# A change to a kernel

A Trainium2 kernel in raw Bass. Each change is traced through the code before it is run; then its result is given, and at the end why.

## The inputs

From the reference program:

~~~python
D_MODEL = 1024
BATCH = 1
SEQ = 256
DEPTH = 1
EPS = 1e-6
GRID_W = 64
D_MIX = D_MODEL
GLA_HEADS = 4
GLA_DK = 64
GLA_DV = 128
GLA_KEY_WIDTH = GLA_HEADS * GLA_DK
GLA_WIDTH = GLA_HEADS * GLA_DV
GLA_GATE_RANK = 16
GLA_GATE_NORM = 16.0
GLA_CHUNK = 64
ATT_HEADS = 8
ATT_KV_HEADS = 2
ATT_HEAD_DIM = 64
ATT_WIDTH = ATT_HEADS * ATT_HEAD_DIM
ATT_KV_WIDTH = ATT_KV_HEADS * ATT_HEAD_DIM
Q_BLOCK = 128
ROPE_THETA = 10000.0
N_GROUPS = 8
EXPERTS_PER_GROUP = 8
N_EXPERTS = N_GROUPS * EXPERTS_PER_GROUP
TOP_K = 2
D_EXPERT = 512
MOE_BLOCK = 128
IN_SIZES = (GLA_KEY_WIDTH, GLA_KEY_WIDTH, GLA_WIDTH, GLA_WIDTH,
            GLA_GATE_RANK, GLA_GATE_RANK,
            ATT_WIDTH, ATT_KV_WIDTH, ATT_KV_WIDTH)
D_IN = 2336
N_MEM = 256
NORM_EPS = 1e-6
NEG_INF = -1e30
MIX_WIDTH = D_MODEL
MOBA_WIDTH = MIX_WIDTH // 2
RET_WIDTH = MIX_WIDTH - MOBA_WIDTH
MOBA_HEAD_DIM = 64
MOBA_HEADS = MOBA_WIDTH // MOBA_HEAD_DIM
MOBA_BLOCK = 256
MOBA_TOPK = 3
MOBA_Q_BLOCK = 32
def setup_inputs(seed=0):
    out = dict(first_inputs(seed))
    for name, value in second_inputs(seed + 1).items():
        if name != "x":
            out[name + "_2"] = value
    return out
def setup_inputs(seed=0):
    import zlib
    import numpy as np
    out = dict(_drawn_inputs(seed))
    spreads = {}
    factors = {'gla_up_fwd_bias': 2.936,
     'gla_out_gain': 3.78,
     'q_norm_gain': 2.859,
     'k_norm_gain': 2.768,
     'b_group': 4.863,
     'b_expert': 5.897,
     'att_out_gain': 4.025,
     'norm2_gain': 2.816}
    for name, (base, spread) in spreads.items():
        noise = np.random.default_rng([zlib.crc32(name.encode()), seed]).standard_normal(out[name].shape)
        drawn = base * np.exp(spread * noise) if base else spread * noise
        out[name] = __import__('jax').numpy.asarray(drawn.astype(out[name].dtype))
    for name, factor in factors.items():
        out[name] = (out[name] * factor).astype(out[name].dtype)
    return out
~~~

## The kernel

This version passes the check below. Parts that the changes do not touch are left out, as marked.

~~~python
from contextlib import ExitStack
import numpy as np
import concourse.bass as bass
from concourse import mybir
F32 = mybir.dt.float32
I32 = mybir.dt.int32
ALU = mybir.AluOpType
ACT = mybir.ActivationFunctionType
AX = mybir.AxisListType
P = 128
SEQ, D = 256, 1024
TT = SEQ // P
KD = D // P
EPS = 1e-6
GLA_H, GLA_DK, GLA_DV, GLA_CHUNK, GLA_RANK = 4, 64, 128, 64, 16
GATE_NORM = 16.0
GQA_H, GQA_KV, HD = 8, 2, 64
NG, EPG, NE, F_EXP = 8, 8, 64, 512
D_IN = 2336
# ... lines 20 to 26 stand in the diff
KF = D_FF // P
GU_COLS = 256
N_GU = D_FF // GU_COLS
RING, SLOT = 6, 4096
TOK = 32
BATCH = 4
NB = NE // BATCH
MAX_ROUNDS = SEQ // TOK
NEG = -1e30
# ... lines 36 to 38 left out
PRE_UNITS = 10
GQA_PAIRS = [(0, 2), (1, 3), (4, 6), (5, 7)]
MOE_UNITS = [(part, q) for q in range(BATCH) for part in ("gate", "up", "down")]
assert len(MOE_UNITS) == 2 * RING
def shape_constants():
# ... lines 44 to 47 left out
    half = GLA_CHUNK // 2
# ... lines 49 to 52 left out
    cols = {
# ... lines 54 to 63 left out
        "slot": np.tile(np.arange(TOK), (P, 1)),
# ... lines 65 to 74 left out
    at, n = {}, 0
    for name, a in cols.items():
        at[name] = (n, n + a.shape[1])
        n += a.shape[1]
    c1 = np.concatenate([np.asarray(a, f) for a in cols.values()], 1)
    causal = np.where(t <= s, 0.0, NEG)
# ... lines 81 to 101 left out
def build(nc, t_in, consts, out):
    c1_at, c2_at = consts["c1_at"], consts["c2_at"]
    with ExitStack() as ctx:
# ... lines 105 to 128 left out
        def S(name):
            name = counted.get(name, (name,))[0]
            if name not in sems:
                sems[name] = ctx.enter_context(nc.semaphore(name))
            return sems[name]
        def at(name, value):
            _, base, stride = counted.get(name, (name, 0, 1))
            return S(name), base + stride * value
        ring = sb("ring", RING * SLOT)
        x = sb("x", TT * D).rearrange("p (t d) -> p t d", t=TT)
        xn = sb("xn", TT * D).rearrange("p (t d) -> p t d", t=TT)
        xT_ = sb("xT", KD * SEQ)
        xT = xT_.rearrange("p (k s) -> p k s", k=KD)
        mix_ = sb("mix", TT * D)
        mix = mix_.rearrange("p (t d) -> p t d", t=TT)
        big = sb("big", 6144)
        aux = sb("aux", 7680)
# ... lines 146 to 151 left out
        stat = sb("stat", 128)
# ... lines 153 to 156 left out
        def C2(name, lo=0, hi=None):
            a, b = c2_at[name]
            return c2[:, a + lo:(b if hi is None else a + hi)]
        ident = C1("ident")
        bank = [ctx.enter_context(nc.psum_tensor(f"bank{i}", [P, 512], F32)) for i in range(8)]
# ... lines 162 to 164 left out
        def slot(g):
            return ring[:, (g % RING) * SLOT:(g % RING + 1) * SLOT]
# ... lines 167 to 195 left out
        negmax = stat[:, 64:80]
        esum = stat[:, 80:96]
        ersum = stat[:, 96:112]
# ... lines 199 to 222 left out
        proj2 = big[:, :].rearrange("p (t c) -> p t c", t=TT)
        xn_flat = xn[:, :, :].rearrange("p t d -> p (t d)")
        c_kT = aux[:, 4096:6144].rearrange("p (k s) -> p k s", k=KD)
        c_v = aux[:, 0:2048].rearrange("p (t d) -> p t d", t=TT)
# ... lines 227 to 238 stand in the diff
        rope_tmp = xn_flat.rearrange("p (n t c) -> p n t c", n=4, t=TT)
        ret_o = xn_flat[:, 0:1024].rearrange("p (t c) -> p t c", t=TT)
        ret_g = xn_flat[:, 1024:2048].rearrange("p (t c) -> p t c", t=TT)
        y = mix
        c_qT = big[:, 0:2048].rearrange("p (k s) -> p k s", k=KD)
        ffT = big[:, 0:KF * SEQ].rearrange("p (k s) -> p k s", k=KF)
        ff_e = xn_flat[:, 0:1024].rearrange("p (i c) -> p i c", i=4)
# ... lines 246 to 252 left out
        G2 = PRE_UNITS + len(MOE_UNITS)
        post = []
# ... lines 255 to 266 left out
        for u in range(N_GU):
            w = t_in["w_gate_up_2"][0]
            post.append(((chunks(w)[:, :, GU_COLS * u:GU_COLS * (u + 1)],
                          chunks(w)[:, :, D_FF + GU_COLS * u:D_FF + GU_COLS * (u + 1)]),
                         lambda s: s.rearrange("p (k w c) -> p k w c", k=KD, w=2), "gu_mm", 2 * u + 2))
        FF_PARTS = [(0, 8), (8, 16), (16, 22)]
        for half in range(2):
# ... lines 274 to 282 stand in the diff
            for t in range(TT):
                sp.dma_start(x[:, t, :], x_rows[:, t, :]).then_inc(S(f"x_in{t}"), 16)
            for g, (c, n) in enumerate(IN_UNITS):
                src = chunks(t_in["w_in"][0])[:, :, c:c + n]
                dst = slot(g)[:, 0:KD * n].rearrange("p (k c) -> p k c", k=KD)
                if g == 0:
                    sp.dma_start(dst[:, 0:4, :], src[:, 0:4, :]).then_inc(S("w1_first"), 16)
                    sp.dma_start(dst[:, 4:8, :], src[:, 4:8, :]).then_inc(S("w1_in0"), 16)
                else:
                    sp.dma_start(dst, src).then_inc(S(f"w1_in{g}"), 16)
            for g in range(RING, PRE_UNITS):
                sp.wait_ge(*at(*slot_read[g - RING]))
                w, u = (t_in["w_out"], OUT_G.index(g)) if g in OUT_G else (t_in["w_ckv_2"], CK_G.index(g))
                sp.dma_start(slot(g).rearrange("p (k c) -> p k c", k=KD), chunks(w[0])[:, :, 512 * u:512 * (u + 1)]
                             ).then_inc(S(f"w1_in{g % RING}"), 16)
            def moe_load(u, expert):
                part, _ = MOE_UNITS[u]
                w = t_in["w_" + part][0, expert].rearrange("e (p k) c -> p (e k c)", p=P)
                sp.dma_start(slot(PRE_UNITS + u), w).then_inc(S(f"moe_in{u % RING}"), 16)
            def moe_slot_free(u, done):
                part, q = MOE_UNITS[u - RING]
                n = done + q + 1 if u >= RING else done - BATCH + q + 1
                sp.wait_ge(*at("moe_d" if part == "down" else "moe_gu", n))
            def experts_of(b, u):
                return bass.ds(b * BATCH + MOE_UNITS[u][1], 1)
            for u in range(RING):
                if PRE_UNITS + u - RING == SCRATCH:
                    sp.wait_ge(*at("gla_o", TT))
                    sp.wait_ge(*at("gqa_pv", len(GQA_PAIRS) * TT))
                    sp.wait_ge(*at("mix_n", TT))
                else:
                    sp.wait_ge(*at(*slot_read[PRE_UNITS + u - RING]))
                moe_load(u, bass.ds(MOE_UNITS[u][1], 1))
            with sp.Fori(0, NB - 1) as b:
# ... lines 317 to 319 left out
                for u in range(RING):
                    moe_slot_free(u, b * BATCH + BATCH)
                    moe_load(u, experts_of(b + 1, u))
            for u in range(RING, 2 * RING):
                moe_slot_free(u, (NB - 1) * BATCH)
                moe_load(u, experts_of(NB - 1, u))
            sp.wait_ge(*at("rounds_ready", 1))
            rounds = sp.value_load(rounds_i[0:1, 0:1], min_val=1, max_val=MAX_ROUNDS)
            with sp.If(rounds > 1):
                with sp.Fori(1, rounds) as c, sp.Fori(0, NB) as b:
                    for u in range(2 * RING):
# ... lines 331 to 349 stand in the diff
            sp.wait_ge(*at("stored", 16 * TT))
        @block.gpsimd
        def _(pool):
            def load(dst, src, name):
                pool.dma_start(dst, src).then_inc(S(name), 16)
# ... lines 355 to 358 left out
            W = GLA_H * GLA_DK
            load(gate_up[0:16, 0:W], t_in["gla_up_fwd"][0], "gateup_in")
# ... lines 361 to 371 left out
            def rstd(name, n, width, col, ready):
                pool.wait_ge(*at(f"{name}_ss", ready))
                pool.tensor_scalar(stat[:, col:col + n], stat[:, col:col + n], 1.0 / width, EPS, ALU.mult,
                                   ALU.add).then_inc(S("pool_chain"), 1)
# ... lines 376 to 410 left out
                rstd_tile("pm", t, 38)
# ... lines 412 to 418 left out
                rstd_tile("pc", t, 50)
# ... lines 420 to 427 left out
        def _(pe):
            def transposes(name, src, t, b0=None):
                if b0 is None:
                    pe.wait_ge(*at(f"{name}_n", t + 1))
                    b0 = 4 + 2 * t
                for k in range(KD):
                    i = pe.transpose(bank[b0 + k // 4][:, (k % 4) * P:(k % 4 + 1) * P],
                                     src[:, t, k * P:(k + 1) * P], ident)
                i.then_inc(S(f"{name}_tp"), 1)
            def wait_T(name, t):
                pe.wait_ge(*at(f"{name}_Ta", t + 1))
                pe.wait_ge(*at(f"{name}_Tv", t + 1))
            def product(name, lhsT, u, t, w, n=512):
                for k in range(KD):
                    i = pe.matmul(bank[(2 * u + t) % 4][:, 0:n], lhsT[:, k, t * P:(t + 1) * P], w[:, k, :],
                                  start=(k == 0), stop=(k == KD - 1))
                i.then_inc(S(f"{name}_mm"), 1)
            def linear(name, T, lhsT, u, w, n=512):
                for t in range(TT):
                    if u == 0:
                        wait_T(T, t)
                    if u >= 2:
# ... lines 450 to 456 stand in the diff
                        for k in range(KD):
                            i = pe.matmul(bank[j0 + jj][:, m * SEQ + lo:m * SEQ + hi],
                                          w[:, k, (2 * jj + m) * P:(2 * jj + m + 1) * P], rhsT[:, k, lo:hi],
                                          start=(k == 0), stop=(k == KD - 1))
                    if hi == SEQ:
                        i.then_inc(S(f"{name}_mm"), 1)
            def attention(pe, name, units, qk, v_of, dv, pr, prT, key_tiles, score_banks, lag, before_third=None):
                NSB, NPR = len(score_banks), pr.shape[1]
                heads = units // TT
                order = [(t, h) for t in range(TT) for h in range(heads)]
# ... lines 467 to 754 left out
            with pe.Fori(0, rounds) as c, pe.Fori(0, NB) as b:
                it = c * NB + b
                def arrive(part, q):
                    u = MOE_UNITS.index((part, q))
                    pe.wait_ge(*at(f"moe_in{u % RING}", it * 32 + 16 * (u // RING + 1)))
# ... lines 760 to 770 left out
                def down(q):
# ... lines 772 to 796 left out
                for q in range(BATCH):
                    hidden_pair(q)
                    down(q)
# ... lines 800 to 802 left out
                for half in range(2):
                    for t in range(TT):
                        n = 2 * half + t
                        if n >= 2:
                            pe.wait_ge(*at("moe_xadd", it * 4 + n))
                        pe.matmul(bank[2 + n % 2][:, :], sel_gateT[:, t * P:(t + 1) * P],
# ... lines 809 to 815 stand in the diff
            def out_linear(name, T, g, next_T):
                for t in range(TT):
                    wait_T(T, t)
                    for u in range(2):
                        if t == 0:
                            post_wait(pe, g + u)
                        if (t, u) == (1, 1):
                            transposes(next_T, xn, 0)
                        product(name, xT, u, t, unit_of(g + u))
            def emptied(name, n):
                for t in range(TT):
                    pe.wait_ge(*at(f"{name}_ev{t}", n))
            pe.wait_ge(*at("moe_x", 1))
            for u in range(2):
                post_linear("cv", "mm", memT, u, u)
# ... lines 831 to 886 stand in the diff
            attention(pe, "cross", 8, lambda h, t: [(c_qT[:, 2 * h + m, t * P:(t + 1) * P], c_kT[:, 2 * h + m, :])
                                                    for m in range(2)],
                      lambda h, t, k: c_v[:, k, h * CROSS_D:(h + 1) * CROSS_D], CROSS_D, probs2, probsT2,
                      lambda t: TT, (2, 3), 1)
            for t in range(TT):
                transposes("cmix", mix, t)
# ... lines 893 to 899 stand in the diff
                                      w[:, k, gu, (j % 2) * P:(j % 2 + 1) * P],
                                      xT[:, k, lo:hi], start=(k == 0), stop=(k == KD - 1))
                if hi == SEQ:
                    i.then_inc(S("gu_mm"), 1)
            wait_T("pf", 0)
            for j in range(4):
                if j % 2 == 0:
                    post_wait(pe, 14 + j // 2)
                hidden(j, 0, P)
                if j == 1:
                    transposes("pf", xn, 1)
            wait_T("pf", 1)
            for j in range(4):
                hidden(j, P, SEQ)
            for j in range(4, KF):
                if j % 2 == 0:
# ... lines 916 to 930 stand in the diff
                    i.then_inc(S("down_mm"), 1)
        @block.scalar
        def _(act):
            A = nc.scalar.activation
            act_chain = [0]
            def link(i):
                i.then_inc(S("act_chain"), 1)
                act_chain[0] += 1
                act.wait_ge(*at("act_chain", act_chain[0]))
            def squares(name, src, col, junk, ready):
# ... lines 941 to 946 left out
            def evac_T(name, gain=None, dst=xT, tiles=range(TT), b0=(4, 6)):
                for t in tiles:
                    act.wait_ge(*at(f"{name}_tp", t + 1))
                    src = bank[b0[t]]
                    if gain is None:
                        i = A(dst[:, 0:4, t * P:(t + 1) * P], src[:, :].rearrange("p (k s) -> p k s", k=4), ACT.Copy)
                    else:
                        for k in range(4):
                            i = A(dst[:, k, t * P:(t + 1) * P], src[:, k * P:(k + 1) * P], ACT.Copy,
                                  scale=col_gain[:, gain, k:k + 1])
                    i.then_inc(S(f"{name}_Ta"), 1)
            def softmax(name, units, pr, key_tiles, score_banks, tile0_out=None):
                heads, NSB, NPR = units // TT, len(score_banks), pr.shape[1]
                for n in range(units):
                    act.wait_ge(*at(f"{name}_nm", n + 1))
                    if n >= NPR:
                        act.wait_ge(*at(f"{name}_ptp", n - NPR + 1))
                    if n == heads + 5 and tile0_out:
                        tile0_out()
                    w = key_tiles(n // heads) * P
                    src = bank[score_banks[n % NSB]][:, 0:w] if name != "moba" else pr[:, n % NPR, 0:w]
                    A(pr[:, n % NPR, 0:w], src, ACT.Exp, bias=negmax[:, n:n + 1],
                      accum_out=esum[:, n:n + 1]).then_inc(S(f"{name}_exp"), 1)
# ... lines 970 to 974 left out
            squares("n1", x, 0, mix, lambda t: act.wait_ge(*at(f"x_in{t}", 16)))
# ... lines 976 to 979 left out
            def in_evac(u):
                c, n = IN_UNITS[u]
                act.wait_ge(*at("in_mm", 2 * u + 1))
                A(proj[:, 0, c:c + n], bank[0][:, 0:n], ACT.Copy, scale=stat[:, 0:1]).then_inc(S("in_ev0"), 1)
# ... lines 984 to 1001 left out
            for i4 in range(4):
# ... lines 1003 to 1005 left out
                A(key_exp[:, i4, :, :], b.rearrange("p (t w c) -> p t w c", t=TT, w=2)[:, :, 0, :], ACT.Exp,
                  scale=-1.0 / GATE_NORM).then_inc(S("sum_exp"), 1)
# ... lines 1008 to 1018 left out
            def gqa_exp(n):
# ... lines 1020 to 1022 left out
                for j, h in enumerate(GQA_PAIRS[n % 4]):
                    c = 8 * (n // 4) + h
                    i = A(probs[:, n % 2, j * SEQ:(j + 1) * SEQ], bank[2 + n % 2][:, j * SEQ:(j + 1) * SEQ], ACT.Exp,
                          bias=negmax[:, c:c + 1], accum_out=esum[:, c:c + 1])
                i.then_inc(S("gqa_exp"), 1)
            def gla_copies(t):
                act.wait_ge(*at("gla_o", t + 1))
                for odd in range(2):
                    src = bank[6 + odd][:, 0:2 * P].rearrange("p (r d) -> p r d", r=2)
                    for dst, f, name in ((o_gla[:, t, :], ACT.Copy, "gla_oc"), (gate_tmp[:, 1, t, :], ACT.Square, "gla_sq")):
                        A(dst.rearrange("p (r o d) -> p r o d", r=2, o=2)[:, :, odd, :], src, f).then_inc(S(name), 1)
# ... lines 1034 to 1047 left out
            for t in range(TT):
                act.wait_ge(*at(f"in_ev{t}", 5))
                A(gla_sg[:, t, :], proj[:, t, C_GG:C_GG + 512], ACT.Silu).then_inc(S("gg_silu"), 1)
# ... lines 1051 to 1057 left out
            for t in range(TT):
# ... lines 1059 to 1062 left out
                A(xn[:, t, :].rearrange("p (k q) -> p q k", k=KD), x[:, t, :].rearrange("p (q k) -> p q k", k=KD), ACT.Copy,
                  scale=stat[:, 4 + t:5 + t]).then_inc(S("n2_n"), 1)
            act.wait_ge(*at("route_d", 1))
            A(rg[1], rg[0], ACT.Exp).then_inc(S("route_e"), 1)
            act.wait_ge(*at("route_d", 2))
            A(rs[6], rs[5], ACT.Exp).then_inc(S("route_e"), 1)
# ... lines 1069 to 1073 left out
            with act.Fori(0, rounds) as c, act.Fori(0, NB) as b:
                it = c * NB + b
                act.wait_ge(*at("moe_selT_tp", it + 1))
                A(sel_gateT, bank[5][:, 0:SEQ], ACT.Copy).then_inc(S("moe_selT"), 1)
# ... lines 1078 to 1081 left out
                for q in range(BATCH):
                    act.wait_ge(*at("moe_gu", it * BATCH + q + 1))
                    A(eg[:, q % 2, :], bank[q % 2][:, 0:P], ACT.Silu).then_inc(S("moe_e"), 1)
                    act.wait_ge(*at("moe_d", it * BATCH + q + 1))
                    for m in range(2):
                        i = A(y_batch[TOK * q:TOK * (q + 1), SEQ * m:SEQ * (m + 1)],
                              bank[6 + q % 2][TOK * m:TOK * (m + 1), 0:SEQ], ACT.Copy)
                    i.then_inc(S("moe_y_a"), 1)
            squares("fin", x, 6, mix, lambda t: act.wait_ge(*at("moe_x", 1)))
            def evac_even(name, n, dst_of, bank_of, scale=1.0):
                for u in range(n):
                    act.wait_ge(*at(f"{name}_mm", 2 * u + 1))
                    A(dst_of(u), bank_of(u), ACT.Copy, scale=scale).then_inc(S(f"{name}_ev0"), 1)
            def two_chunks(dst, j):
                return dst[:, 2 * j:2 * j + 2, :].rearrange("p k s -> p (k s)")
# ... lines 1097 to 1126 stand in the diff
            def y_square(name, of, col, t):
                act.wait_ge(*at(f"{name}_ev{t}", 2))
                square(of, y, col, xn, t)
            def y_and_next(name, of, col, nx, next_col, gain):
                y_half(name, 0)
                for t in range(TT):
                    y_square(name, of, col, t)
                    act.wait_ge(*at(f"{of}_x", t + 1))
                    square(nx, x, next_col, mix, t)
# ... lines 1136 to 1141 left out
            for j in range(KF):
# ... lines 1143 to 1145 left out
                A(ff_e[:, j % 4, :], bank[j % 4][:, 0:SEQ], ACT.Silu).then_inc(S("ff_silu"), 1)
# ... lines 1147 to 1150 left out
        def _(dve):
            V = nc.vector
            dve_chain = [0]
            def link(i):
                i.then_inc(S("dve_chain"), 1)
                dve_chain[0] += 1
                dve.wait_ge(*at("dve_chain", dve_chain[0]))
# ... lines 1158 to 1166 left out
            def evac_T(name, gain=None, dst=xT, tiles=range(TT), b0=(4, 6)):
                for t in tiles:
                    dve.wait_ge(*at(f"{name}_tp", t + 1))
                    src = bank[b0[t] + 1]
# ... lines 1171 to 1176 left out
            def attend(name, units, prT, key_tiles, maximum, lag, output):
                heads = units // TT
                for n in range(units + lag):
                    if n < units:
                        dve.wait_ge(*at(f"{name}_sc", n + 1))
                        maximum(n)
                    if n == heads + lag + 1:
                        output(0)
                    if n >= lag:
                        m = n - lag
                        dve.wait_ge(*at(f"{name}_ptp", m + 1))
                        if m >= 2:
                            dve.wait_ge(*at(f"{name}_pv", m - 1))
                        w = key_tiles(m // heads) * P
                        V.tensor_copy(prT[:, m % 2, 0:w], bank[6 + m % 2][:, 0:w]).then_inc(S(f"{name}_PT"), 1)
                output(1)
            def plain_max(name, score_banks):
                return lambda n: V.tensor_reduce(negmax[:, n:n + 1], bank[score_banks[n % len(score_banks)]][:, 0:SEQ], AX.X, ALU.max,
                                                 negate=True).then_inc(S(f"{name}_nm"), 1)
# ... lines 1196 to 1403 left out
            link(V.tensor_scalar(rounds_f[0:1, 0:7], C1("rounds")[0:1, :], rs[3][0:1, 0:1], 1.0, ALU.is_lt, ALU.add,
                                 accum_out=rounds_f[0:1, 7:8]))
            V.tensor_copy(rounds_i[0:1, 0:1], rounds_f[0:1, 7:8]).then_inc(S("rounds_ready"), 1)
            link(V.tensor_copy(slots_now, C1("slot")))
# ... lines 1408 to 1414 left out
            with dve.Fori(0, rounds) as c:
                with dve.Fori(0, NB) as b:
# ... lines 1417 to 1435 left out
                    V.tensor_tensor(xg[:, 4:8, :], bank[3][:, :].rearrange("p (k s) -> p k s", k=4),
                                    moe_gain[:, 4:8].unsqueeze(2).to_broadcast([P, 4, P]), ALU.mult).then_inc(S("moe_xg_v"), 1)
# ... lines 1438 to 1451 left out
                    for n in range(4):
                        half, t = n // 2, n % 2
                        xs = x[:, t, half * 512:(half + 1) * 512]
                        dve.wait_ge(*at("moe_cmb", it * 4 + n + 1))
                        V.tensor_tensor(xs, xs, bank[2 + n % 2][:, :], ALU.add).then_inc(S("moe_xadd"), 1)
                    assert links[0] == LINKS
                V.tensor_scalar(slots_now, slots_now, float(TOK), None, ALU.add).then_inc(S("moe_round"), 1)
                dve.wait_ge(*at("moe_round", c + 1))
            dve.wait_ge(*at("moe_xadd", rounds * (4 * NB) + 1))
            V.memset(stat[:, 121:122], 0.0).then_inc(S("moe_x"), 1)
            dve.wait_ge(*at("finalgain_in", 16))
            scaled("fin", x, 6, row_gain[:, 1, :], x, "x_final")
            def evac_odd(name, n, dst_of, bank_of, scale=None):
                for u in range(n):
                    dve.wait_ge(*at(f"{name}_mm", 2 * u + 2))
                    if scale is None:
                        i = V.tensor_copy(dst_of(u), bank_of(u))
                    else:
                        i = V.tensor_scalar(dst_of(u), bank_of(u), scale, None, ALU.mult)
                    i.then_inc(S(f"{name}_ev1"), 1)
            def two_chunks(dst, j):
                return dst[:, 2 * j:2 * j + 2, :].rearrange("p k s -> p (k s)")
            scaled("pm", x, 38)
            evac_odd("cv", 2, lambda u: c_v[:, 1, 512 * u:512 * (u + 1)], lambda u: bank[(2 * u + 1) % 4][:, :])
# ... lines 1476 to 1543 stand in the diff
                link(V.scalar_tensor_tensor(y[:, t, :], y[:, t, :], stat[:, col + t:col + t + 1], row_gain[:, row, :],
                                            ALU.mult, ALU.mult))
                V.tensor_tensor(x[:, t, :], x[:, t, :], y[:, t, :], ALU.add).then_inc(S(signal), 1)
# ... lines 1547 to 1599 left out
~~~

## The check

Each version is built for the chip and then run in the instruction-level simulator with its race detector on. The run must end, and the outputs must be finite and agree with the reference within bounds. A version can fail by a data race, a semaphore race, a deadlock, NaN or inf, wrong values, a read of memory that it has not written, or a refusal by the build. The simulator fills memory that was never written with NaN and refuses most reads of bytes that still belong to an earlier tile.

## Change 1, to the kernel above

~~~diff
--- before.py
+++ after.py
@@ -20,7 +20,11 @@
 C_GQ, C_GK, C_GV, C_GG, C_Z, C_AQ, C_AK, C_AV = 0, 256, 512, 1024, 1536, 1568, 2080, 2208
 D_IN2 = 3072
 C_MQ, C_MK, C_MV, C_RQ, C_RK, C_RV, C_RG = 0, 512, 1024, 1536, 1792, 2048, 2560
-IN2_UNITS = [C_MQ, C_MK, C_RQ, C_MV, C_RV, C_RG]
+IN2_UNITS = [C_MQ, C_MK, C_MV, C_RQ, C_RV, C_RG]
+MOBA_GROUPS = [(0, (0, 2, 4, 6)), (0, (1, 3, 5, 7)), (1, (0, 2)), (1, (4, 6)), (1, (1, 3)), (1, (5, 7))]
+POST_SLOTS = (4, 5, 0, 1, 2)
+POST_SCRATCH = 3
+POST_RING = len(POST_SLOTS)
 MOBA_H, RET_H, RET_DK, RET_DV = 8, 4, 64, 128
 CROSS_H, CROSS_D = 4, 256
 D_FF = 2816
@@ -227,12 +231,14 @@
         mem = row_gain
         mem_junk = aux[:, 1024:3072].rearrange("p (t d) -> p t d", t=TT)
         memT = c2[:, :].rearrange("p (k s) -> p k s", k=KD)
-        m_qT = xT_[:, 0:1024].rearrange("p (r s) -> p r s", r=4)
-        m_kT = xT_[:, 1024:2048].rearrange("p (r s) -> p r s", r=4)
+        post_scratch = slot(POST_SCRATCH)
+        m_qT = post_scratch[:, 0:1024].rearrange("p (r s) -> p r s", r=4)
+        m_kT = post_scratch[:, 1024:2048].rearrange("p (r s) -> p r s", r=4)
+        m_probs = post_scratch[:, 2048:3072].rearrange("p (i c) -> p i c", i=2)
+        m_probsT = post_scratch[:, 3072:3584]
         r_qT = aux[:, 2048:2560].rearrange("p (r s) -> p r s", r=2)
         r_kT = aux[:, 2560:3072].rearrange("p (r s) -> p r s", r=2)
         probs2 = aux[:, 3072:3584].rearrange("p (i c) -> p i c", i=2)
-        m_probs = aux[:, 6912:7680].rearrange("p (i c) -> p i c", i=3)
         probsT2 = aux[:, 3584:4096].rearrange("p (i c) -> p i c", i=2)
         r_scores = aux[:, 6144:7680].rearrange("p (h c) -> p h c", h=RET_H)
         r_square = aux[:, 6144:7168].rearrange("p (t c) -> p t c", t=TT)
@@ -274,9 +280,11 @@
             for n, (k0, k1) in enumerate(FF_PARTS):
                 post.append((chunks(t_in["w_down_2"][0])[:, k0:k1, 512 * half:512 * half + 512],
                              lambda s, m=k1 - k0: s[:, 0:512 * m].rearrange("p (k c) -> p k c", k=m),
-                             "down_mm", 2 * TT))
+                             "down_mm", TT * (half + 1)))
+        def post_slot(u):
+            return slot(POST_SLOTS[u % POST_RING])
         def post_wait(eng, u):
-            eng.wait_ge(*at(f"w2_in{u % RING}", 32 * (u // RING + 1)))
+            eng.wait_ge(*at(f"w2_in{u % POST_RING}", 32 * (u // POST_RING + 1)))
         block = ctx.enter_context(nc.Block())
         @block.sync
         def _(sp):
@@ -331,19 +339,19 @@
                         moe_slot_free(u, c * NE + b * BATCH)
                         moe_load(u, experts_of(b, u))
             for u, (src, view, signal, value) in enumerate(post):
-                if u < RING:
-                    part, q = MOE_UNITS[u + RING]
+                if u < POST_RING:
+                    part, q = MOE_UNITS[RING + (POST_SLOTS[u] - G2) % RING]
                     sp.wait_ge(S("moe_d" if part == "down" else "moe_gu"), rounds * NE + (q + 2 - BATCH))
                 else:
-                    sp.wait_ge(*at(post[u - RING][2], post[u - RING][3]))
-                dst = view(slot(G2 + u))
+                    sp.wait_ge(*at(post[u - POST_RING][2], post[u - POST_RING][3]))
+                dst = view(post_slot(u))
                 if isinstance(src, tuple):
                     for w in range(2):
-                        sp.dma_start(dst[:, :, w, :], src[w]).then_inc(S(f"w2_in{u % RING}"), 16)
+                        sp.dma_start(dst[:, :, w, :], src[w]).then_inc(S(f"w2_in{u % POST_RING}"), 16)
                 else:
                     h = src.shape[1] // 2
-                    sp.dma_start(dst[:, 0:h, :], src[:, 0:h, :]).then_inc(S(f"w2_in{u % RING}"), 16)
-                    sp.dma_start(dst[:, h:, :], src[:, h:, :]).then_inc(S(f"w2_in{u % RING}"), 16)
+                    sp.dma_start(dst[:, 0:h, :], src[:, 0:h, :]).then_inc(S(f"w2_in{u % POST_RING}"), 16)
+                    sp.dma_start(dst[:, h:, :], src[:, h:, :]).then_inc(S(f"w2_in{u % POST_RING}"), 16)
             for t in range(TT):
                 sp.wait_ge(*at("ffn_x", t + 1))
                 sp.dma_start(out_rows[:, t, :], x[:, t, :]).then_inc(S("stored"), 16)
@@ -450,7 +458,7 @@
                         pe.wait_ge(*at(f"{name}_ev{t}", u - 1))
                     product(name, lhsT, u, t, w, n)
             def linear_T(name, g, rhsT, j0=0, tiles=slice(0, SEQ)):
-                w = slot(g).rearrange("p (k c) -> p k c", k=KD)
+                w = post_slot(g).rearrange("p (k c) -> p k c", k=KD)
                 lo, hi = tiles.start, tiles.stop
                 for jj in range(2):
                     for m in range(2):
@@ -809,7 +817,7 @@
                                   y_batch[:, half * 512:(half + 1) * 512], start=True, stop=True
                                   ).then_inc(S("moe_cmb"), 1)
             def unit_of(g):
-                return slot(G2 + g).rearrange("p (k c) -> p k c", k=KD)
+                return post_slot(g).rearrange("p (k c) -> p k c", k=KD)
             def post_linear(name, T, lhsT, u, g):
                 post_wait(pe, g)
                 linear(name, T, lhsT, u, unit_of(g))
@@ -831,56 +839,127 @@
             for t in range(TT):
                 transposes("pm", xn, t)
             emptied("cv", 2)
-            for u in range(6):
-                if u == 5:
-                    emptied("in2", 5)
-                    pe.wait_ge(*at("rope", 1))
-                    for w, c0 in enumerate((C_MQ, C_MK)):
-                        for r in range(4):
-                            for t in range(TT):
-                                i = pe.transpose(bank[4 + 2 * w + r // 2][:, (r % 2) * SEQ + t * P:(r % 2) * SEQ + (t + 1) * P],
-                                                 proj2[:, t, c0 + r * P:c0 + (r + 1) * P], ident)
-                            if r % 2 == 1:
-                                i.then_inc(S("m_tp"), 1)
+            def in2_products():
+                for u in range(6):
+                    post_wait(pe, 2 + u)
+                    w = unit_of(2 + u)
+                    for t in range(TT):
+                        if u == 0:
+                            wait_T("pm", t)
+                        else:
+                            pe.wait_ge(*at(f"in2_ev{t}", u))
+                        for k in range(KD):
+                            i = pe.matmul(bank[t][:, :], xT[:, k, t * P:(t + 1) * P], w[:, k, :], start=(k == 0),
+                                          stop=(k == KD - 1))
+                            if k == KD - 1:
+                                i.then_inc(S("in2_mm"), 1)
+                            yield
+            in2_steps = in2_products()
+            def project2(n):
+                for _ in range(n):
+                    next(in2_steps)
+            project2(38)
+            pe.wait_ge(*at("rope", 1))
+            for w, c0 in enumerate((C_MQ, C_MK)):
+                for r in range(4):
+                    for t in range(TT):
+                        i = pe.transpose(bank[2 + 2 * w + r // 2][:, (r % 2) * SEQ + t * P:(r % 2) * SEQ + (t + 1) * P],
+                                         proj2[:, t, c0 + r * P:c0 + (r + 1) * P], ident)
+                    if r % 2 == 1:
+                        i.then_inc(S("m_tp"), 1)
+            project2(6)
+            def moba_scores(n):
+                if n >= 2:
+                    pe.wait_ge(*at("moba_nm", n - 1))
+                t, heads = MOBA_GROUPS[n]
+                w = (t + 1) * P
+                for j, h in enumerate(heads):
+                    o = 64 * (h % 2)
+                    i = pe.matmul(bank[2 + n % 2][:, j * w:(j + 1) * w], m_qT[o:o + 64, h // 2, t * P:(t + 1) * P],
+                                  m_kT[o:o + 64, h // 2, 0:w], start=True, stop=True)
+                i.then_inc(S("moba_sc"), 1)
+            def moba_turn(n):
+                pe.wait_ge(*at("moba_exp", n + 1))
+                if n >= 1:
+                    pe.wait_ge(*at("moba_PT", n))
+                for c in range(4):
+                    i = pe.transpose(bank[4][:, c * P:(c + 1) * P], m_probs[:, n % 2, c * P:(c + 1) * P], ident)
+                i.then_inc(S("moba_ptp"), 1)
+            def moba_values(n):
+                pe.wait_ge(*at("moba_PT", n + 1))
+                if n == 0:
+                    for t in range(TT):
+                        pe.wait_ge(*at(f"in2_ev{t}", 3))
+                if n == 2:
+                    pe.wait_ge(*at("moba_o", 1))
+                t, heads = MOBA_GROUPS[n]
+                for j, h in enumerate(heads):
+                    for k in range(t + 1):
+                        i = pe.matmul(bank[5][:, h * HD:(h + 1) * HD], m_probsT[:, ((t + 1) * j + k) * P:((t + 1) * j + k + 1) * P],
+                                      proj2[:, k, C_MV + h * HD:C_MV + (h + 1) * HD], start=(k == 0), stop=(k == t))
+                i.then_inc(S("moba_pv"), 1)
+            def ret_scores(h):
+                r, o = h // 2, 64 * (h % 2)
+                if h == 0:
+                    pe.wait_ge(*at("r_T", 2))
+                if h >= 2:
+                    pe.wait_ge(*at("ret_decayed", h - 1))
+                b = bank[6 + h % 2]
+                pe.matmul(b[:, 0:SEQ], r_kT[o:o + 64, r, 0:P], r_qT[o:o + 64, r, :], start=True, stop=True)
+                pe.matmul(b[:, SEQ:SEQ + P], r_kT[o:o + 64, r, P:SEQ], r_qT[o:o + 64, r, P:SEQ], start=True,
+                          stop=True).then_inc(S("ret_sc"), 1)
+            pe.wait_ge(*at("m_T", 4))
+            for n in range(8):
+                if n < 6:
+                    moba_scores(n)
+                if n >= 2:
+                    moba_values(n - 2)
+                if 1 <= n < 7:
+                    moba_turn(n - 1)
+                project2(5)
+                if n == 5:
                     pe.wait_ge(*at("rope", 2))
                     for w, c0 in enumerate((C_RQ, C_RK)):
                         for r in range(2):
                             for t in range(TT):
-                                i = pe.transpose(bank[w][:, r * SEQ + t * P:r * SEQ + (t + 1) * P],
+                                i = pe.transpose(bank[6 + w][:, r * SEQ + t * P:r * SEQ + (t + 1) * P],
                                                  proj2[:, t, c0 + r * P:c0 + (r + 1) * P], ident)
                         i.then_inc(S("r_tp"), 1)
-                post_linear("in2", "pm", xT, u, 2 + u)
-            emptied("in2", 6)
-            pe.wait_ge(*at("r_T", 2))
-            for h in range(RET_H):
-                r, o = h // 2, 64 * (h % 2)
-                pe.matmul(bank[h][:, 0:SEQ], r_kT[o:o + 64, r, 0:P], r_qT[o:o + 64, r, :], start=True, stop=True)
-                pe.matmul(bank[h][:, SEQ:SEQ + P], r_kT[o:o + 64, r, P:SEQ], r_qT[o:o + 64, r, P:SEQ], start=True,
-                          stop=True).then_inc(S("ret_sc"), 1)
+                if n >= 6:
+                    ret_scores(2 * (n - 6))
+                    ret_scores(2 * (n - 6) + 1)
+            project2(4)
             pe.wait_ge(*at("ret_decayed", RET_H))
+            for t in range(TT):
+                pe.wait_ge(*at(f"in2_ev{t}", 5))
             for t in range(TT):
                 for h in range(RET_H):
                     for k in range(t + 1):
                         c = t * P if k == 0 else SEQ
-                        i = pe.matmul(bank[t][:, h * P:(h + 1) * P], r_scores[:, h, c:c + P],
+                        i = pe.matmul(bank[6 + t][:, h * P:(h + 1) * P], r_scores[:, h, c:c + P],
                                       proj2[:, k, C_RV + h * P:C_RV + (h + 1) * P], start=(k == 0), stop=(k == t))
                 i.then_inc(S("ret_o"), 1)
-            pe.wait_ge(*at("m_T", 4))
-            attention(pe, "moba", 16, lambda h, t: (m_qT[64 * (h % 2):64 * (h % 2) + 64, h // 2, t * P:(t + 1) * P],
-                                                    m_kT[64 * (h % 2):64 * (h % 2) + 64, h // 2, :]),
-                      lambda h, t, k: proj2[:, k, C_MV + h * HD:C_MV + (h + 1) * HD], HD, m_probs, probsT2,
-                      lambda t: t + 1, (2, 3, 0, 1), 2, lambda: pe.wait_ge(*at("ret_oc", TT)))
-            pe.wait_ge(*at("mix2_n", TT))
-            for t in range(TT):
-                transposes("mix2", mix, t)
-            out_linear("out2", "mix2", 8, "pc")
+            project2(6)
+            transposes("mix2", mix, 0)
+            project2(2)
+            emptied("in2", 6)
+            for t in range(TT):
+                wait_T("mix2", t)
+                for u in range(2):
+                    if t == 0:
+                        post_wait(pe, 8 + u)
+                    if (t, u) == (0, 1):
+                        transposes("mix2", mix, 1)
+                    if (t, u) == (1, 1):
+                        transposes("pc", xn, 0)
+                    product("out2", xT, u, t, unit_of(8 + u))
             emptied("out2", 2)
             for t in range(TT):
                 wait_T("pc", t)
                 for u in range(2):
                     if t == 0:
                         post_wait(pe, 10 + u)
-                    linear_T("cq", G2 + 10 + u, xT, 2 * u, slice(t * P, (t + 1) * P))
+                    linear_T("cq", 10 + u, xT, 2 * u, slice(t * P, (t + 1) * P))
                     if (t, u) == (0, 0):
                         transposes("pc", xn, 1)
             emptied("cq", 2)
@@ -893,7 +972,7 @@
             out_linear("co", "cmix", 12, "pf")
             emptied("co", 2)
             def hidden(j, lo, hi):
-                w = slot(G2 + 14 + j // 2).rearrange("p (k w c) -> p k w c", k=KD, w=2)
+                w = post_slot(14 + j // 2).rearrange("p (k w c) -> p k w c", k=KD, w=2)
                 for gu in range(2):
                     for k in range(KD):
                         i = pe.matmul(bank[j % 4][:, gu * SEQ + lo:gu * SEQ + hi],
@@ -916,15 +995,15 @@
                     post_wait(pe, 14 + j // 2)
                 pe.wait_ge(*at("ff_h", j - 3))
                 hidden(j, 0, SEQ)
-            for t in range(TT):
-                for half in range(2):
+            for half in range(2):
+                for t in range(TT):
                     for n, (k0, k1) in enumerate(FF_PARTS):
                         g = 14 + N_GU + 3 * half + n
                         if t == 0:
                             post_wait(pe, g)
                         if (t, half) == (0, 0):
                             pe.wait_ge(*at("ff_h", k1))
-                        w = slot(G2 + g)[:, 0:512 * (k1 - k0)].rearrange("p (k c) -> p k c", k=k1 - k0)
+                        w = post_slot(g)[:, 0:512 * (k1 - k0)].rearrange("p (k c) -> p k c", k=k1 - k0)
                         for k in range(k0, k1):
                             i = pe.matmul(bank[4 + 2 * half + t][:, :], ffT[:, k, t * P:(t + 1) * P], w[:, k - k0, :],
                                           start=(k == 0), stop=(k == KF - 1))
@@ -1097,30 +1176,45 @@
             squares("pm", x, 38, mix, lambda t: act.wait_ge(*at("x_final", t + 1)))
             evac_even("cv", 2, lambda u: c_v[:, 0, 512 * u:512 * (u + 1)], lambda u: bank[(2 * u) % 4][:, :])
             evac_T("pm", 1)
-            evac_even("in2", 5, lambda u: proj2[:, 0, IN2_UNITS[u]:IN2_UNITS[u] + 512], lambda u: bank[(2 * u) % 4][:, :])
-            act.wait_ge(*at("r_tp", 1))
-            A(two_chunks(r_qT, 0), bank[0][:, :], ACT.Copy).then_inc(S("r_T"), 1)
-            act.wait_ge(*at("in2_mm", 11))
-            A(proj2[:, 0, IN2_UNITS[5]:IN2_UNITS[5] + 512], bank[2][:, :], ACT.Copy).then_inc(S("in2_ev0"), 1)
+            def in2_evac(u):
+                act.wait_ge(*at("in2_mm", 2 * u + 1))
+                A(proj2[:, 0, IN2_UNITS[u]:IN2_UNITS[u] + 512], bank[0][:, :], ACT.Copy).then_inc(S("in2_ev0"), 1)
+            def moba_exp(n):
+                act.wait_ge(*at("moba_nm", n + 1))
+                t, heads = MOBA_GROUPS[n]
+                w = (t + 1) * P
+                for j, h in enumerate(heads):
+                    c = MOBA_H * t + h
+                    p = m_probs[:, n % 2, j * w:(j + 1) * w]
+                    i = A(p, p, ACT.Exp, bias=negmax[:, c:c + 1], accum_out=esum[:, c:c + 1])
+                i.then_inc(S("moba_exp"), 1)
+            in2_evac(0)
+            in2_evac(1)
             for r in range(2):
                 act.wait_ge(*at("m_tp", r + 1))
-                if r == 0:
-                    act.wait_ge(*at("in2_mm", 12))
-                A(two_chunks(m_qT, r), bank[4 + r][:, :], ACT.Copy, scale=HD ** -0.5).then_inc(S("m_T"), 1)
+                A(two_chunks(m_qT, r), bank[2 + r][:, :], ACT.Copy, scale=HD ** -0.5).then_inc(S("m_T"), 1)
+            in2_evac(2)
+            moba_exp(0)
+            moba_exp(1)
+            in2_evac(3)
+            for n in range(2, 6):
+                moba_exp(n)
+            in2_evac(4)
+            act.wait_ge(*at("r_tp", 1))
+            A(two_chunks(r_qT, 0), bank[6][:, :], ACT.Copy).then_inc(S("r_T"), 1)
+            in2_evac(5)
+            for t in range(TT):
+                act.wait_ge(*at("ret_o", t + 1))
+                A(r_square[:, t, :], bank[6 + t][:, :], ACT.Square).then_inc(S("ret_sq"), 1)
+                A(ret_o[:, t, :], bank[6 + t][:, :], ACT.Copy).then_inc(S("ret_oc"), 1)
             act.wait_ge(*at("rope", 2))
-            act.wait_ge(*at("in2_ev0", 6))
-            act.wait_ge(*at("in2_ev1", 6))
-            A(ret_g, proj2[:, :, C_RG:C_RG + 512], ACT.Silu).then_inc(S("rg_silu"), 1)
-            act.wait_ge(*at("ret_o", TT))
-            for t in range(TT):
-                A(r_square[:, t, :], bank[t][:, :], ACT.Square).then_inc(S("ret_sq"), 1)
-            for t in range(TT):
-                A(ret_o[:, t, :], bank[t][:, :], ACT.Copy).then_inc(S("ret_oc"), 1)
-            softmax("moba", 16, m_probs, lambda t: t + 1, (2, 3, 0, 1))
+            for t in range(TT):
+                act.wait_ge(*at(f"in2_ev{t}", 6))
+                A(ret_g[:, t, :], proj2[:, t, C_RG:C_RG + 512], ACT.Silu).then_inc(S("rg_silu"), 1)
             evac_T("mix2")
             def y_half(name, t):
                 for u in range(2):
-                    act.wait_ge(*at(f"{name}_mm", 2 * t + u + 1))
+                    act.wait_ge(*at(f"{name}_mm", 2 * u + t + 1 if name == "down" else 2 * t + u + 1))
                     A(y[:, t, 512 * u:512 * (u + 1)], bank_y(name, u, t)[:, :], ACT.Copy).then_inc(S(f"{name}_ev{t}"), 1)
             def bank_y(name, u, t):
                 return bank[4 + 2 * u + t] if name == "down" else bank[(2 * u + t) % 4]
@@ -1476,68 +1570,100 @@
             evac_T("pm", 1)
             def in2_evac(u):
                 dve.wait_ge(*at("in2_mm", 2 * u + 2))
-                V.tensor_copy(proj2[:, 1, IN2_UNITS[u]:IN2_UNITS[u] + 512], bank[(2 * u + 1) % 4][:, :]
+                V.tensor_copy(proj2[:, 1, IN2_UNITS[u]:IN2_UNITS[u] + 512], bank[1][:, :]
                               ).then_inc(S("in2_ev1"), 1)
-            for u in range(3):
-                in2_evac(u)
-            dve.wait_ge(*at("in2_ev0", 3))
-            dve.wait_ge(*at("in2_ev1", 3))
             dve.wait_ge(*at("c2_in", 16))
-            for c0, nh, hw, name in ((C_MQ, 2 * MOBA_H, 8, "moba"), (C_RQ, 2 * RET_H, 32, "ret")):
+            def rope(c0, nh, hw, name):
                 v = proj2[:, :, c0:c0 + nh * HD].rearrange("p t (h d) -> p t h d", d=HD)
                 lo, hi = v[:, :, :, 0:hw], v[:, :, :, hw:2 * hw]
                 cos, sin = (C2(f"{name}_{f}").rearrange("p (t d) -> p t d", t=TT).unsqueeze(2)
                             .to_broadcast([P, TT, nh, hw]) for f in ("cos", "sin"))
                 tmp = [rope_tmp[:, n, :, 0:nh * hw].rearrange("p t (h d) -> p t h d", d=hw) for n in range(4)]
-                if name == "ret":
-                    dve.wait_ge(*at("rope", 1))
                 for n, (a, b) in enumerate(((lo, cos), (hi, sin), (hi, cos), (lo, sin))):
                     i = V.tensor_tensor(tmp[n], a, b, ALU.mult)
                 link(i)
                 link(V.tensor_tensor(lo, tmp[0], tmp[1], ALU.subtract))
                 V.tensor_tensor(hi, tmp[2], tmp[3], ALU.add).then_inc(S("rope"), 1)
-                in2_evac(3 if name == "moba" else 4)
-            dve.wait_ge(*at("r_tp", 2))
-            V.tensor_copy(two_chunks(r_kT, 0), bank[1][:, :]).then_inc(S("r_T"), 1)
-            in2_evac(5)
+            def moba_max(n):
+                t, heads = MOBA_GROUPS[n]
+                w, c = (t + 1) * P, MOBA_H * t + heads[0]
+                dve.wait_ge(*at("moba_sc", n + 1))
+                if n >= 2:
+                    dve.wait_ge(*at("moba_ptp", n - 1))
+                p = m_probs[:, n % 2, :].rearrange("p (j s) -> p j s", s=w)
+                link(V.tensor_tensor(p, bank[2 + n % 2][:, :].rearrange("p (j s) -> p j s", s=w),
+                                     C2("causal", 2 * P - w, 2 * P).unsqueeze(1).to_broadcast([P, len(heads), w]), ALU.add))
+                V.tensor_reduce(negmax[:, c:c + 2 * len(heads) - 1:2], p, AX.X, ALU.max, negate=True
+                                ).then_inc(S("moba_nm"), 1)
+            def moba_PT(n):
+                dve.wait_ge(*at("moba_ptp", n + 1))
+                if n >= 1:
+                    dve.wait_ge(*at("moba_pv", n))
+                V.tensor_copy(m_probsT, bank[4][:, :]).then_inc(S("moba_PT"), 1)
+            def moba_output(t):
+                dve.wait_ge(*at("moba_pv", 2 if t == 0 else 6))
+                link(V.reciprocal(ersum[:, 8 * t:8 * t + 8], esum[:, 8 * t:8 * t + 8]))
+                V.tensor_tensor(mix[:, t, 0:512].rearrange("p (h d) -> p h d", d=HD),
+                                bank[5][:, :].rearrange("p (h d) -> p h d", d=HD),
+                                ersum[:, 8 * t:8 * t + 8].unsqueeze(2).to_broadcast([P, 8, HD]), ALU.mult
+                                ).then_inc(S("moba_o"), 1)
             W = SEQ + P
-            for h in range(RET_H):
+            def ret_decay(h):
                 dve.wait_ge(*at("ret_sc", h + 1))
-                V.tensor_tensor(r_scores[:, h, :], bank[h][:, 0:W], C2("decay", h * W, (h + 1) * W), ALU.mult
+                V.tensor_tensor(r_scores[:, h, :], bank[6 + h % 2][:, 0:W], C2("decay", h * W, (h + 1) * W), ALU.mult
                                 ).then_inc(S("ret_decayed"), 1)
+            in2_evac(0)
+            in2_evac(1)
+            dve.wait_ge(*at("in2_ev0", 2))
+            dve.wait_ge(*at("in2_ev1", 2))
+            rope(C_MQ, 2 * MOBA_H, 8, "moba")
             for r in range(2):
                 dve.wait_ge(*at("m_tp", 3 + r))
-                V.tensor_copy(two_chunks(m_kT, r), bank[6 + r][:, :]).then_inc(S("m_T"), 1)
+                V.tensor_copy(two_chunks(m_kT, r), bank[4 + r][:, :]).then_inc(S("m_T"), 1)
+            in2_evac(2)
+            moba_max(0)
+            moba_max(1)
+            moba_PT(0)
+            moba_max(2)
+            moba_PT(1)
+            moba_max(3)
+            moba_output(0)
+            moba_PT(2)
+            in2_evac(3)
+            moba_max(4)
+            moba_PT(3)
+            dve.wait_ge(*at("rope", 1))
+            dve.wait_ge(*at("in2_ev0", 4))
+            dve.wait_ge(*at("in2_ev1", 4))
+            rope(C_RQ, 2 * RET_H, 32, "ret")
+            moba_max(5)
+            moba_PT(4)
+            dve.wait_ge(*at("r_tp", 2))
+            V.tensor_copy(two_chunks(r_kT, 0), bank[7][:, :]).then_inc(S("r_T"), 1)
+            moba_PT(5)
+            ret_decay(0)
+            ret_decay(1)
+            in2_evac(4)
+            moba_output(1)
+            ret_decay(2)
+            ret_decay(3)
             dve.wait_ge(*at("ret_sq", TT))
             V.tensor_reduce(stat[:, 40:48], r_square[:, :, :].rearrange("p t (h d) -> p (t h) d", h=RET_H), AX.X,
                             ALU.add).then_inc(S("ret_ss"), 1)
             dve.wait_ge(*at("ret_ss", 1))
-            def ret_output():
-                dve.wait_ge(*at("ret_rstd", 1))
-                ro = ret_o[:, :, :].rearrange("p t (h d) -> p (t h) d", h=RET_H)
-                dve.wait_ge(*at("ret_oc", TT))
-                link(V.tensor_tensor(ro, ro, stat[:, 40:48].unsqueeze(2).to_broadcast([P, TT * RET_H, RET_DV]), ALU.mult))
-                dve.wait_ge(*at("rg_silu", 1))
-                link(V.tensor_tensor(mix[:, :, 512:1024], ret_o, ret_g, ALU.mult))
-            def masked_max(n):
-                w = (n // MOBA_H + 1) * P
-                link(V.tensor_tensor_reduce(m_probs[:, n % 3, 0:w], bank[(2, 3, 0, 1)[n % 4]][:, 0:w], C2("causal", 2 * P - w, 2 * P),
-                                            1.0, -3e38, ALU.add, ALU.max, ersum[:, n:n + 1]))
-                V.tensor_scalar(negmax[:, n:n + 1], ersum[:, n:n + 1], -1.0, None, ALU.mult).then_inc(S("moba_nm"), 1)
-            def moba_output(t):
-                if t == 0:
-                    ret_output()
-                dve.wait_ge(*at("moba_pv", MOBA_H * (t + 1)))
-                link(V.reciprocal(ersum[:, 8 * t:8 * t + 8], esum[:, 8 * t:8 * t + 8]))
-                V.tensor_tensor(mix[:, t, 0:512].rearrange("p (h d) -> p h d", d=HD),
-                                bank[4 + t][:, :].rearrange("p (h d) -> p h d", d=HD),
-                                ersum[:, 8 * t:8 * t + 8].unsqueeze(2).to_broadcast([P, 8, HD]), ALU.mult
-                                ).then_inc(S("mix2_n"), 1)
-            attend("moba", 16, probsT2, lambda t: t + 1, masked_max, 2, moba_output)
+            dve.wait_ge(*at("ret_rstd", 1))
+            ro = ret_o[:, :, :].rearrange("p t (h d) -> p (t h) d", h=RET_H)
+            dve.wait_ge(*at("ret_oc", TT))
+            link(V.tensor_tensor(ro, ro, stat[:, 40:48].unsqueeze(2).to_broadcast([P, TT * RET_H, RET_DV]), ALU.mult))
+            for t in range(TT):
+                if t == 1:
+                    in2_evac(5)
+                dve.wait_ge(*at("rg_silu", t + 1))
+                V.tensor_tensor(mix[:, t, 512:1024], ret_o[:, t, :], ret_g[:, t, :], ALU.mult).then_inc(S("mix2_n"), 1)
             evac_T("mix2")
             def y_half(name, bank_of):
                 for u in range(2):
-                    dve.wait_ge(*at(f"{name}_mm", 2 + u + 1))
+                    dve.wait_ge(*at(f"{name}_mm", 2 * u + 2 if name == "down" else 2 + u + 1))
                     V.tensor_copy(y[:, 1, 512 * u:512 * (u + 1)], bank_of(u)[:, :]).then_inc(S(f"{name}_ev1"), 1)
             def add_normed(of, col, row, signal, t):
                 dve.wait_ge(*at(f"{of}_rstd", t + 1))
~~~

### Trace

1. The hunks, in order.
   - Constants: `IN2_UNITS` reordered; `MOBA_GROUPS`, `POST_SLOTS`, `POST_SCRATCH` added.
   - Views: `m_qT`, `m_kT`, `m_probs` move into ring slot 3, and `m_probsT` is added there.
   - Post list: the `down_mm` value becomes `TT * (half + 1)`; `post_wait` counts modulo 5.
   - SP: post loads go round five slots.
   - PE `linear_T`, `unit_of`, `hidden`: read through `post_slot`.
   - PE main body: in2 products as a generator on banks 0, 1; moba on banks 2 to 5; retention on banks 6, 7.
   - PE down: `half` outer, `t` inner.
   - ACT and DVE: program order rewritten, waits per tile, `down_mm` numbers changed.

2. Post slots. G2 = 10 + 12 = 22. Slot 4 gives (4-22)%6 = 0, so MoE unit 6, which lived in slot 16%6 = 4. Slots 5, 0, 1, 2 give units 7 to 10. Slot 3 belonged to unit 11, `("down", 3)`. Its first new writer is ACT's `m_qT` copy after `m_tp`, which PE raises long after its last MoE matmul, and PE had waited for that DMA. Closed.

3. Can a five-deep ring deadlock in the down phase? Units 25 to 27 are half 0 and 28 to 30 are half 1. Unit 30 waits on `post[25]`, `down_mm` >= 2. With `half` outer the counts are (0,0)=1, (0,1)=2, (1,0)=3, (1,1)=4, so 2 arrives before half 1 starts. ACT waits 2u+1 (1, 3) for t=0 and DVE 2u+2 (2, 4), matching banks 4+2u+t. For the gate/up units, 19 replaces 14 after `gu_mm` >= 2. Closed.

4. The generator makes 6·2·8 = 96 steps; the calls ask for 38+6+40+4+6+2 = 96. Step s has u = s//16, t = (s//8)%2. Units 0 and 1 are C_MQ and C_MK, so the first rope needs `in2_ev` >= 2 on both sides, as written. Unit 3 starts at C_RQ and holds RQ and RK; the second rope waits for 4. Unit 4 is RV, and the retention product waits for 5.

5. Moba banks. The m transposes fill banks 2, 3 (q) and 4, 5 (k). ACT drains 2+r and DVE 4+r, and PE waits `m_T` >= 4. Groups hold heads of one parity, so one row tile writes each score bank at a time; reuse waits `moba_nm` >= n-1. For t=0, 4·128 = 512 columns; for t=1, 2·256 = 512. Chunk `(t+1)*j+k` matches the transposes. `negmax` slices: c=0 gives 0:7:2, four columns; c=12 gives 12:15:2, two. Bank 5 is overwritten by t=1 only after `moba_o` >= 1. Closed.

6. Buffer reuse in slot 3. `moba_max(n)` rewrites `m_probs[n%2]` after `moba_ptp` >= n-1, so turn n-2 has been read. `moba_PT(n)` rewrites `m_probsT` after `moba_pv` >= n. `moba_turn(n)` rewrites bank 4 after `moba_PT` >= n. Each closes on its wait.

7. Could the three programs wait in a circle?
   - n=0 runs steps 44 to 48. Step 47 raises `in2_mm` to 6, freeing DVE's `in2_evac(2)`; step 48 needs `in2_ev0` >= 3, which ACT gives before `moba_exp(0)`.
   - n=3 runs 59 to 63, raising `in2_mm` to 8 for DVE's `in2_evac(3)`, which follows `moba_PT(2)`, whose turn 2 came earlier in n=3.
   - n=5: step 72 needs `in2_ev1` >= 4, given. `rope` >= 2 comes after `moba_PT(3)`, whose turn 3 is in n=4.
   - n=7: step 79 raises `in2_mm` to 10 for `in2_evac(4)`; `ret_scores(2)` and `(3)` need `ret_decayed` 1 and 2, both earlier on DVE.
   - The tail: step 87 raises 11 for ACT's `in2_evac(5)`; steps 94, 95 raise 12 after `mix2_n` >= 1, which DVE gives before its own `in2_evac(5)`. No circle.

8. Tile 0 of `xT` is rewritten by `evac_T("mix2")`, and steps 94, 95 read `xT`. Those steps have t=1 and read columns 128 to 255; tile 0 is columns 0 to 127. Disjoint. Tile 1 follows `mix2_tp` >= 2, after step 95. Closed.

9. Retention outputs. PE runs t=0 then t=1 into banks 6 and 7, raising `ret_o` once after each. ACT used to wait `ret_o` >= TT before any square; that wait is gone. It now does:
   `act.wait_ge(*at("ret_o", t + 1))`
   `A(r_square[:, t, :], bank[6 + t][:, :], ACT.Square)`
   The banks differ, so PSUM is fine: ACT reads bank 6 while PE writes bank 7. Is the SBUF destination free at `ret_o` = 1?

10. The kept views are `r_scores = aux[:, 6144:7680]`, h=4 of 384, and `r_square = aux[:, 6144:7168]`, t=2 of 512. They share memory. `r_square[:, 0, :]` is columns 6144 to 6655: all of head 0's scores (6144 to 6527) and head 1's first 128 (6528 to 6655).

11. PE's t=1 matmuls take `r_scores[:, h, c:c + P]` with c = 128 for k=0 and c = 256 for k=1. For h=0 they are columns 6272 to 6399 and 6400 to 6527, inside the range being written. For h=1, c=128 starts at 6656, outside. So two stationary reads of head 0 conflict with ACT's first square.

12. Does anything else order them? After `ret_o` = 1, PE goes straight into t=1 without a wait on ACT. ACT's preceding work is `in2_evac(5)`, which depends on step 87, before either retention product. DVE's `ret_decayed` orders only the writes of `r_scores`. Nothing makes ACT wait for PE's second increment before the t=0 square. The Trainium skill's architecture page says engines run in parallel and synchronize only through semaphores, so the read and the write are unordered. The second square, columns 6656 to 7167, waits `ret_o` >= 2 and is safe.

13. Remaining places. `ret_o` and `ret_g` lie in `xn_flat`, formerly `rope_tmp`; the first follows `ret_o` from PE, which waited `rope` >= 2, and the second waits `rope` >= 2 directly. `mix2_n` now comes only from the right half of `mix`, but the left half was written earlier on the same VectorE queue with a chain wait between. Lines behind `out2`, `cq` and `co` signals are left out and not needed.

14. The slot, bank and wait counts hold, and no deadlock appears. The fault is the shortened wait of step 9 against the aliased `aux` columns. It exists on every schedule, since no chain of semaphores joins the two accesses, and the timing makes a real overlap likely: PE begins t=1 just as ACT is released. Wrong head 0 outputs could follow, but the race detector should report first. Forecast: a data race in SBUF between ACT's `r_square[:, 0, :]` write and PE's t=1 reads of `r_scores`.

Verdict before the run: it fails with a data race (chance of passing: 4 in 100).

### Result

The version failed with a data race.

~~~text
RaceCondition: Single-core race (core 0)
WRITE(aux) without proper synchronization with prior op READ(aux) which is PE instruction #4119, but this WRITE is only synchronized with PE instructions through #4118.
Prior Instruction I-1655 :  PE Matmult out=[dt.float32@bank7_set:[[512, 128], [1, 128]]] in=[dt.float32@big_set+2048:[[6144, 128], [1, 128]], dt.float32@aux_set+6272:[[7680, 128], [1, 128]]] start_tensor_calc=True stop_tensor_calc=False tile_size=(128, 128) tile_position=(0, 0) 
Current Instruction I-2887 : ACT Activation wait:S[ret_o]>=1 out=[dt.float32@aux_set+6144:[[7680, 128], [1, 512]]] in=[dt.float32@bank6_set:[[512, 128], [1, 512]], 0, 1, 0] func=ActivationFunctionType.Square  update:S[ret_sq]++1
~~~

## Trying a fix

Steps 9 to 12 found this fault. Current I-2887 is ACT's t=0 square into aux columns 6144 to 6655 after `ret_o` >= 1; prior I-1655 is PE's t=1 matmul into bank7, reading head 0's scores from aux+6272. ACT must wait for both `ret_o` increments.

~~~diff
--- before.py
+++ after.py
@@ -1205,5 +1205,5 @@
             in2_evac(5)
             for t in range(TT):
-                act.wait_ge(*at("ret_o", t + 1))
+                act.wait_ge(*at("ret_o", TT))
                 A(r_square[:, t, :], bank[6 + t][:, :], ACT.Square).then_inc(S("ret_sq"), 1)
                 A(ret_o[:, t, :], bank[6 + t][:, :], ACT.Copy).then_inc(S("ret_oc"), 1)
~~~

The second `ret_o` increment sits on PE's last t=1 retention matmul, so every read of `r_scores` precedes either square. PE needs nothing from ACT between its two increments, and ACT has finished `in2_evac(5)` before this wait, so no circle forms. No count or space changes; banks 6 and 7 are reused only after `mix2_n`. The remaining risk is a second fault hidden behind this one, in the rewritten tail or the post ring. Chance of passing: 87 in 100.

The patched version passed the check.

The run confirms that both `ret_o` increments close the race; the patched version was not run on a chip. It cures the fault. Given up is the per-tile overlap: ACT's tile 0 square and copy no longer run beside PE's t=1 products. The copy writes only `ret_o` columns and does not need that wait, so placing it at `ret_o` >= 1, ahead of a square that waits for TT, would keep part of the overlap; that order was not run.

## Why change 1 failed

The message gives the deciding rule: a write must be synchronized with the prior read. Before the change the same two views shared columns, and `act.wait_ge(*at("ret_o", TT))` stood ahead of both squares and protected the scores. The Trainium skill's architecture page agrees: engines run in parallel, and unsynchronized access to one memory is a real hazard. A chip could therefore feed squared outputs into the tile 1 products; the failing version was not run on one.

The trace in hindsight. Steps 9 to 12 decided it, and they hold: the shortened `ret_o` wait, the shared aux columns, and the two head 0 reads.

The passing run supports the closings of steps 2 to 8 in the simulator, since the patched version leaves those lines alone. Step 2 partly rested on left-out MoE lines of PE; step 13 set aside the left-out lines behind `out2`, `cq` and `co`.

To carry over. When a wait for all tiles is split into one wait per tile, list every view that shares columns with the destination, and check that no other engine can still be reading or writing those columns for a later tile when the earlier wait is met.
